# A change to a kernel

A Trainium2 kernel in Tile. Each change is traced through the code before it is run; then its result is given, and at the end why.

## The inputs

From the reference program:

~~~python
D_MODEL = 1024
BATCH = 1
SEQ = 256
DEPTH = 2
NORM_EPS = 1e-6
GLA_HEADS = 4
GLA_DV = D_MODEL // 8
GLA_DK = GLA_DV // 2
GLA_LOWRANK = 16
GLA_TAU = 16.0
GLA_CHUNK = 64
NSA_HEADS = 8
NSA_KV_GROUPS = 2
NSA_HEAD_DIM = D_MODEL // 16
CMP_BLOCK = 32
CMP_STRIDE = 16
CMP_HIDDEN = 4 * NSA_HEAD_DIM
SEL_BLOCK = 64
N_SELECT = 8
WINDOW = 512
Q_BLOCK = 128
D_INNER = 2 * D_MODEL
SSM_HEAD_DIM = 64
SSM_HEADS = D_INNER // SSM_HEAD_DIM
SSM_GROUPS = 4
SSM_STATE = 128
CONV_K = 4
SSM_CHUNK = 64
CONV_CH = D_INNER + 2 * SSM_GROUPS * SSM_STATE
FFN_DENSE = ((8 * D_MODEL // 3 + 127) // 128) * 128
N_EXPERTS = 8
TOP_K = 2
FFN_EXPERT = 7 * D_MODEL // 2
N_EVEN = (DEPTH + 1) // 2
N_ODD = DEPTH // 2
HYB_SPLITS = (GLA_HEADS * GLA_DK, GLA_HEADS * GLA_DK, GLA_HEADS * GLA_DV, GLA_LOWRANK, GLA_HEADS * GLA_DV,
              NSA_HEADS * NSA_HEAD_DIM, 6 * NSA_KV_GROUPS * NSA_HEAD_DIM, 3 * NSA_HEADS)
HYB_IN = sum(HYB_SPLITS)
SSM_SPLITS = (D_INNER, CONV_CH, SSM_HEADS)
~~~

The reference program's inputs, by name, type and shape:

~~~text
x: float32 [1, 256, 1024]
c: float32 [1, 1024]
hyb_norm: float32 [1, 1024]
hyb_mod_w: float32 [1, 1024, 3072]
hyb_mod_b: float32 [1, 3072]
hyb_w_in: float32 [1, 1024, 2856]
gla_gk_up: float32 [1, 16, 256]
gla_gk_bias: float32 [1, 256]
gla_out_norm: float32 [1, 128]
nsa_cmp_pe: float32 [1, 2, 32, 64]
nsa_cmp_w1: float32 [1, 2, 2048, 256]
nsa_cmp_w2: float32 [1, 2, 256, 64]
hyb_w_out: float32 [1, 1024, 1024]
dense_norm: float32 [1, 1024]
dense_mod_w: float32 [1, 1024, 3072]
dense_mod_b: float32 [1, 3072]
dense_w_gu: float32 [1, 1024, 5632]
dense_w_down: float32 [1, 2816, 1024]
ssm_norm: float32 [1, 1024]
ssm_mod_w: float32 [1, 1024, 3072]
ssm_mod_b: float32 [1, 3072]
ssm_w_in: float32 [1, 1024, 5152]
ssm_conv_w: float32 [1, 4, 3072]
ssm_conv_b: float32 [1, 3072]
ssm_dt_bias: float32 [1, 32]
ssm_a_log: float32 [1, 32]
ssm_d: float32 [1, 32]
ssm_gate_norm: float32 [1, 2048]
ssm_w_out: float32 [1, 2048, 1024]
moe_norm: float32 [1, 1024]
moe_mod_w: float32 [1, 1024, 3072]
moe_mod_b: float32 [1, 3072]
moe_router: float32 [1, 1024, 8]
moe_w_gu: float32 [1, 8, 1024, 7168]
moe_w_down: float32 [1, 8, 3584, 1024]
final_norm: float32 [1024]
~~~

## The kernel

This version passes the check below. Parts that the changes do not touch are left out, as marked.

~~~python
from contextlib import ExitStack
import numpy as np
import concourse.bass as bass
import concourse.tile as tile
from concourse import mybir
from concourse._compat import with_exitstack
F32 = mybir.dt.float32
BF16 = mybir.dt.bfloat16
F32R = mybir.dt.float32r
I32 = mybir.dt.int32
AF = mybir.ActivationFunctionType
OP = mybir.AluOpType
AX = mybir.AxisListType
D, T, KD = 1024, 256, 8
EPS = 1e-6
NEG = -1e30
FD = 2816
FE = 3584
NE = 8
NCH = FE // 512
MODS = ("hyb", "dense", "ssm", "moe")
_PC, _pc_w = {}, 0
# ... lines 23 to 33 left out
_CS_EARLY = _CS["gmask"][0]
def _consts():
    i = np.arange(128)
    c = np.zeros((128, _cs_w), np.float32)
    def put(n, a):
        s, w = _CS[n]
        a = np.asarray(a, np.float32)
        c[:a.shape[0], s:s + w] = a.reshape(a.shape[0], w)
# ... lines 42 to 45 left out
    put("iota", np.tile(i, (128, 1)))
    e = np.arange(8)
    put("eprev", np.tile((e[None, :] < e[:, None]).reshape(1, 64), (128, 1)))
# ... lines 49 to 56 left out
    slope = 2.0 ** -(np.arange(8) + 1.0)
# ... lines 58 to 74 left out
def _layout(v):
# ... lines 76 to 78 left out
    def cols(a):
        return a.reshape(-1, 128).T
    def ktile(w, n):
        return w.reshape(w.shape[0] // 128, 128, -1, n).transpose(2, 1, 0, 3)
    def chans(w):
        return ktile(w, 128).reshape(-1, 2, 128, 8, 128).transpose(0, 2, 1, 3, 4)
    pc = np.zeros((128, _pc_w), np.float32)
    def put(n, a):
        s, w = _PC[n]
        pc[:a.shape[0], s:s + w] = a.reshape(a.shape[0], w)
    for m in MODS:
        order = [j * 8 + k for k in range(8) for j in range(2)] + list(range(16, 24))
# ... lines 91 to 108 left out
    put("gon", np.tile(f["gla_out_norm"][0], (128, 1)))
# ... lines 110 to 139 left out
def trunk_kernel(ctx: ExitStack, tc: tile.TileContext, d: dict, out: bass.AP, stop=None):
    nc = tc.nc
    V, S, G, PE = nc.vector, nc.scalar, nc.gpsimd, nc.tensor
    PSUM = bass.MemoryType.PSUM
    act = S.activation
    cst = ctx.enter_context(tc.tile_pool(name="cst", bufs=1))
    raw_p = ctx.enter_context(tc.tile_pool(name="raw", bufs=6))
    hl_p = ctx.enter_context(tc.tile_pool(name="hl", bufs=4))
    sm = ctx.enter_context(tc.tile_pool(name="sm", bufs=2))
    ps_p = ctx.enter_context(tc.tile_pool(name="ps", bufs=2, space=PSUM))
    def pbank(tag):
        return ps_p.tile([128, 512], F32, name=tag, bufs=4 if tag == "pa" else 2)
    x = cst.tile([128, 2, D], F32, name="x")
    cs = cst.tile([128, _CS_EARLY], F32, name="cs")
    pc = cst.tile([128, _pc_w], F32, name="pc")
    scb = cst.tile([128, D], F32, name="scb")
# ... lines 156 to 160 left out
    def P(n):
        s, w = _PC[n]
        return pc[:, s:s + w]
    def K(n):
        s, w = _CS[n]
        return cs[:, s:s + w]
    ident = K("ident")
    rings, turn = [(raw_p, 6)], [0]
    def load(ap):
        ap = ap.rearrange("p a b c -> p (a b c)") if len(ap.shape) == 4 else ap.rearrange("p a b -> p (a b)")
        i = turn[0] % sum(n for _, n in rings)
        turn[0] += 1
        for p, n in rings:
            if i < n:
                break
            i -= n
        r = p.tile([128, 2048], F32, name="raw")
        nc.sync.dma_start(r[:, :ap.shape[1]], ap)
        return r[:, :ap.shape[1]]
    def split(r):
        n = r.shape[1]
        hi = hl_p.tile([128, 1024], F32R, name="wh")
        lo = hl_p.tile([128, 1024], F32R, name="wl")
        S.copy(hi[:, :n], r)
        V.tensor_sub(lo[:, :n], r, hi[:, :n].bitcast(F32))
        return hi[:, :n], lo[:, :n]
    def halves(ap):
        r = load(ap)
        n = r.shape[1] // 2
        for j in range(2):
            yield split(r[:, j * n:(j + 1) * n])
    def by_k(w, n):
        return [t.rearrange("p (k n) -> p k n", k=n) for t in w]
    def mm3(ps, a, b, start, stop, **kw):
        PE.matmul(ps, a[0], b[0], start=start, stop=False, **kw)
        PE.matmul(ps, a[0], b[1], start=False, stop=False, **kw)
        PE.matmul(ps, a[1], b[0], start=False, stop=stop, **kw)
    scT = cst.tile([128, 8], F32, name="scT")
    act(scT, P("cT"), AF.Silu)
    silu_c = act(scb, scb, AF.Silu)
    macc = {m: cst.tile([128, 24], F32, name="mac_" + m) for m in MODS}
    junk_p = ctx.enter_context(tc.tile_pool(name="junk", bufs=1))
    def mod_load(m, j0, j1):
        for j in range(j0, j1):
            r = load(d[m + "_mod"][j])
            for q in range(2):
                jk = junk_p.tile([128, D], BF16, name="junk")
                V.scalar_tensor_tensor(jk, r[:, q * D:(q + 1) * D], 1.0, scb, op0=OP.mult, op1=OP.mult,
                                       accum_out=macc[m][:, 2 * j + q:2 * j + q + 1])
    def mod_cols(m, ks=(0, KD)):
        k0, k1 = 2 * ks[0], 2 * ks[1]
        sh, sc = macc[m][:, k0:k1:2], macc[m][:, k0 + 1:k1:2]
        V.tensor_add(macc[m][:, k0:k1], macc[m][:, k0:k1], P(m + "_b")[:, k0:k1])
        V.scalar_tensor_tensor(sc, sc, 1.0, P(m + "_nw")[:, ks[0]:ks[1]], op0=OP.add, op1=OP.mult)
        return sc, sh
    def mod_gate(m):
        g = cst.tile([128, D], F32, name="gate")
        V.tensor_add(macc[m][:, 16:], macc[m][:, 16:], P(m + "_b")[:, 16:])
        for h in range(2):
            ps = pbank("pc")
            for q in range(4):
                k = 4 * h + q
                PE.matmul(ps[:, q * 128:(q + 1) * 128], macc[m][:, 16 + k:17 + k].to_broadcast([128, 128]), ident,
                          start=True, stop=True)
            S.copy(g[:, h * 512:(h + 1) * 512], ps)
        return g
    def rsqrt_(v, shape, pool=None):
        y = (pool or sm).tile(shape, F32, name="rsy")
        t = (pool or sm).tile(shape, F32, name="rst")
        act(t, v, AF.Ln)
        act(y, t, AF.Exp, scale=-0.5)
        V.tensor_mul(t, y, y)
        V.scalar_tensor_tensor(t, t, -0.5, v, op0=OP.mult, op1=OP.mult)
        V.scalar_tensor_tensor(y, t, 1.5, y, op0=OP.add, op1=OP.mult)
        return y
    def exp_ln_after(ins):
        with tc.issue_after(ins.ins):
            S.preload_act_table_set("natural_log_exp_and_others")
    exp_ln_after(silu_c)
    xss = cst.tile([128, 4], F32, name="xss")
    def x_square(b, hf):
        jk = junk_p.tile([128, D], BF16, name="junk")
        act(jk[:, :512], x[:, b, hf * 512:(hf + 1) * 512], AF.Square, accum_out=xss[:, 2 * b + hf:2 * b + hf + 1])
    def x_rstd(b):
        v = sm.tile([128, 1], F32, name="xv")
        V.tensor_add(v, xss[:, 2 * b:2 * b + 1], xss[:, 2 * b + 1:2 * b + 2])
        V.tensor_scalar(v, v, 1.0 / D, EPS, op0=OP.mult, op1=OP.add)
        return rsqrt_(v, [128, 1])
    act_p = ctx.enter_context(tc.tile_pool(name="act", bufs=1))
    def hpair():
        return (act_p.tile([128, KD, T], F32R, name="hh"), act_p.tile([128, KD, T], F32R, name="hl"))
    def split_act(hi, lo, ps, A=None, B=None):
        n = ps.shape[-1]
        if A is None:
            S.copy(hi, ps)
            V.tensor_sub(lo, ps, hi.bitcast(F32))
            return
        act(hi, ps, AF.Identity, bias=B, scale=A)
        f = sm.tile([128, T], F32, name="hf")
        V.tensor_scalar(f[:, :n], ps, A, B, op0=OP.mult, op1=OP.add)
        V.tensor_sub(lo, f[:, :n], hi.bitcast(F32))
    def x_diag(b, y):
        dg = sm.tile([128, 128], F32, name="dg")
        V.tensor_scalar(dg, ident, y, None, op0=OP.mult)
        return dg
    def norm_T(dg, sink):
        for k in range(KD):
            if k % 2 == 0:
                ps = pbank("pb" if k % 4 else "pc")
            o_ = (k % 2) * T
            for b in range(2):
                PE.matmul(ps[:, o_ + b * 128:o_ + (b + 1) * 128], x[:, b, k * 128:(k + 1) * 128], dg[b],
                          start=True, stop=True)
            sink(k, ps[:, o_:o_ + T])
    def norm_h(m, dg):
        A, B = mod_cols(m)
        h = hpair()
        norm_T(dg, lambda k, ps: split_act(h[0][:, k], h[1][:, k], ps, A[:, k:k + 1], B[:, k:k + 1]))
        return h
    def proj_ch(h, w, ps, m=128):
        w3 = by_k(w, KD)
        for k in range(KD):
            mm3(ps, [t[:, k] for t in w3], [h[0][:, k], h[1][:, k]], k == 0, k == KD - 1)
    def proj_pair(h, ap):
        ps = pbank("pb")
        for j, w in enumerate(halves(ap)):
            proj_ch(h, w, ps[:, j * T:(j + 1) * T])
        return ps
    def proj_first(h, aps):
        ws = [by_k(w, KD) for ap in aps for w in halves(ap)]
        pss = [pbank("pa") for _ in range(4)]
        for k in range(KD):
            for w, ps in zip(ws, pss):
                mm3(ps[:, :T], [t[:, k] for t in w], [h[0][:, k], h[1][:, k]], k == 0, k == KD - 1)
        return pss
    def out_proj(act1, w, pa, first, last, banks=range(4)):
        for i in banks:
            b, hf = divmod(i, 2)
            mm3(pa[i], [t[:, b * 128:(b + 1) * 128] for t in act1],
                [t[:, hf * 512:hf * 512 + 512] for t in w], first, last)
    def out_last(acts, ws, pa, gate, first=False):
        dg = []
        for i in range(4):
# ... lines 304 to 306 left out
            t = sm.tile([128, 512], F32, name="res", bufs=1)
# ... lines 308 to 315 left out
    def resets(pool, p, n, c, name="resets"):
        t = pool.tile([p, n], BF16, name=name)
        G.memset(t, 1.0)
        G.memset(t.rearrange("p (a b) -> p a b", b=c)[:, :, 0:1], 0.0)
        return t
    def neg_softplus(pool, xt, shape, names=("sp_e", "sp_l", "sp_t")):
        e = pool.tile(shape, F32, name=names[0])
        l = pool.tile(shape, F32, name=names[1])
        V.scalar_tensor_tensor(l, xt, -1.0, xt, op0=OP.mult, op1=OP.min)
        act(e, l, AF.Exp)
        act(l, e, AF.Ln, bias=1.0)
        t = pool.tile(shape, F32, name=names[2])
        V.tensor_scalar(t, e, 1.0, -1.0, op0=OP.add, op1=OP.add)
        V.tensor_sub(e, e, t)
        V.tensor_add(l, l, e)
        return l
    def dump():
        for b in range(2):
            nc.sync.dma_start(out[0, b * 128:(b + 1) * 128], x[:, b])
    dgs = []
    for b in range(2):
        for hf in range(2):
            x_square(b, hf)
        dgs.append(x_diag(b, x_rstd(b)))
    h = hpair()
    with ExitStack() as hx:
        hp = hx.enter_context(tc.tile_pool(name="hyb", bufs=1))
        hw = hx.enter_context(tc.tile_pool(name="hybw", bufs=2))
        hc = hp.tile([128, _cs_w - _CS_EARLY], F32, name="hc")
        nc.sync.dma_start(hc, d["cs"][:, _CS_EARLY:])
        def KH(n):
            s, w = _CS[n]
            return hc[:, s - _CS_EARLY:s - _CS_EARLY + w]
        xnT = [hp.tile([128, 4, T], F32, name=n) for n in ("mbh", "mbl")]
        def keep(k, ps):
            if k % 2:
                S.copy(xnT[k // 4][:, k % 4], ps)
            else:
                V.tensor_copy(xnT[k // 4][:, k % 4], ps)
        norm_T(dgs, keep)
        pt4 = [pbank("pa") for _ in range(4)]
        pc4 = [pbank(t) for t in ("pb", "pc", "pb", "pc")]
        for k in range(KD):
            mod_load("hyb", k, k + 1)
            A, B = mod_cols("hyb", (k, k + 1))
            split_act(h[0][:, k], h[1][:, k], xnT[k // 4][:, k % 4], A, B)
            for j, w in enumerate(halves(d["w_k"][k])):
                if j == 0:
                    for i in range(8):
                        mm3(pc4[i // 2][:, (i % 2) * T:(i % 2 + 1) * T], [t[:, i * 128:(i + 1) * 128] for t in w],
                            [h[0][:, k], h[1][:, k]], k == 0 and i % 2 == 0, k == KD - 1, skip_group_check=True)
                else:
                    for i in range(4):
                        mm3(pt4[i], [t[:, k, (i % 2) * 128:(i % 2 + 1) * 128] for t in h],
                            [t[:, (i // 2) * 512:(i // 2 + 1) * 512] for t in w], k == 0, k == KD - 1)
        cmpT = hp.tile([128, 2, T], F32, name="cmpT")
        kT = hp.tile([128, 2, T], F32, name="kT")
        qbT = hp.tile([128, 4, T], F32, name="qbT")
        qa = hp.tile([128, 2, T], F32, name="qa")
        ka = hp.tile([128, 2, T], F32, name="ka")
        f2 = lambda t: t.rearrange("p a b -> p (a b)")
        dsts = [(qa, 0.125), (ka, 1.0)]
        for t, ps in zip((cmpT, kT), pc4):
            S.copy(f2(t), ps)
        V.tensor_scalar(f2(qbT[:, 0:2]), pc4[2], 0.125, None, op0=OP.mult)
        act(f2(qbT[:, 2:4]), pc4[3], AF.Copy, scale=0.125)
        vtok = hp.tile([128, 2, 256], F32, name="vtok")
        sig = hp.tile([128, 2, 24], F32, name="sig")
        lrT = hp.tile([16, T], F32, name="lrT")
        va = hp.tile([128, 2, 512], F32, name="va")
        ra = hp.tile([128, 2, 512], F32, name="ra")
        def chan(c):
            ps = pbank("pa")
            for j, w in enumerate(halves(d["w_ch"][c])):
                proj_ch(h, w, ps[:, j * T:(j + 1) * T])
            t, sc = dsts[c]
            act(f2(t), ps, AF.Copy, scale=sc)
        def toks(src, done, extra=0):
            pt = [pbank("pa") for _ in range(2)]
            pe = pbank("pa") if extra else None
            for i in range(2):
                for j, w in enumerate(halves(src[i])):
                    w3 = by_k(w, 2)
                    m = w3[0].shape[2] - extra
                    for q in range(2):
                        k = 4 * i + 2 * j + q
                        for b in range(2):
                            mm3(pt[b][:, :m], [t[:, k, b * 128:(b + 1) * 128] for t in h],
                                [t[:, q, :m] for t in w3], k == 0, k == KD - 1)
                        if extra:
                            mm3(pe[:extra, :T], [t[:, q, m:] for t in w3], [t[:, k] for t in h],
                                k == 0, k == KD - 1)
                yield
            done(pt, pe)
        def sm_done(pt, pe):
            for b in range(2):
                S.copy(vtok[:, b], pt[b][:, :256])
                act(sig[:, b], pt[b][:, 256:280], AF.Exp, scale=-1.0)
            V.tensor_scalar(sig, sig, 1.0, None, op0=OP.add)
            V.reciprocal(sig, sig)
            S.copy(lrT, pe[:16, :T])
        for b in range(2):
            V.tensor_copy(va[:, b], pt4[b])
            last = act(ra[:, b], pt4[2 + b], AF.Silu)
        exp_ln_after(last)
        r8 = ra.rearrange("p b (h v) -> p (b h) v", h=4)
        V.tensor_mul(r8, r8, P("gon")[:, None, :].to_broadcast([128, 8, 128]))
        kcT = hp.tile([128, 15], F32, name="kcT")
        vcb = hp.tile([128, 4, 128], F32, name="vcb")
        dup = KH("dup").rearrange("p (g m) -> p g m", g=2)
        cw2 = P("cw2").rearrange("p (a t n) -> p a t n", a=2, t=2)
        blk = hp.tile([128, 16, 2, 16], F32, name="blk")
        G.memset(blk, 0.0)
        def compress(a):
            w1 = [load(d["cw1"][a, e]).rearrange("p (j n) -> p j n", j=8) for e in range(2)]
            pd = pbank("pc")
            for g in range(2):
                PE.matmul(pd[:, g * T:(g + 1) * T], dup[:, g], cmpT[:, a], start=True, stop=True)
                sh = hw.tile([128, T], F32, name="sh")
                S.copy(sh[:64], pd[:64, g * T:(g + 1) * T])
                S.copy(sh[64:, 0:T - 1], pd[64:, g * T + 1:(g + 1) * T])
                for e in range(2):
                    win = sh[:, 16 * e:16 * e + 240].rearrange("p (n s) -> p s n", s=16)
                    pe2 = P("pe")[:, 16 * a + 8 * e:16 * a + 8 * e + 8]
                    V.tensor_add(blk[:, 8 * e:8 * e + 8, g, :15], win[:, 0:16:2],
                                 pe2[:, :, None].to_broadcast([128, 8, 15]))
            yield
            ph = pbank("pc")
            for j in range(16):
                q = 32 * (j % 4)
                PE.matmul(ph[q:q + 32, :256], blk[:, j].rearrange("p g n -> p (g n)"), w1[j // 8][:, j % 8],
                          start=j < 4, stop=j >= 12)
            part = hw.tile([128, 256], F32, name="sh")
            S.copy(part, ph[:, :256])
            pz = pbank("pc")
            for t in range(2):
                PE.matmul(pz[:, t * 32:(t + 1) * 32], part[:, t * 128:(t + 1) * 128], KH("sel32"),
                          start=True, stop=True)
            xs = hw.tile([128, 64], F32, name="gx")
            u = hw.tile([128, 64], F32, name="gu")
            V.tensor_copy(xs, pz[:, :64])
            V.tensor_mul(u, xs, xs)
            V.tensor_scalar(u, u, 0.044715, 1.0, op0=OP.mult, op1=OP.add)
            V.tensor_mul(u, u, xs)
            act(u, u, AF.Exp, scale=-2.0 * (2.0 / np.pi) ** 0.5)
            V.tensor_scalar(u, u, 1.0, None, op0=OP.add)
            V.reciprocal(u, u)
            V.tensor_mul(xs, xs, u)
            yield
            hid = xs.rearrange("p (t g n) -> p t g n", t=2, g=2)[:, :, :, :15]
            pk = pbank("pc")
            if a == 0:
                for g in range(2):
                    for t in range(2):
                        PE.matmul(pk[g * 64:(g + 1) * 64, :15], cw2[:, 0, t], hid[:, t, g], start=t == 0, stop=t == 1)
                V.tensor_copy(kcT, pk[:, :15])
            else:
                vc = hw.tile([128, 128], F32, name="vc", bufs=1)
                for g in range(2):
                    for t in range(2):
                        PE.matmul(pk[:15, g * 64:(g + 1) * 64], hid[:, t, g], cw2[:, 1, t], start=t == 0, stop=t == 1)
                V.tensor_copy(vc[:15], pk[:15, :128])
                pv = pbank("pc")
                PE.matmul(pv[:, :128], KH("sel16")[:15], vc[:15], start=True, stop=True)
                V.tensor_mul(vcb, KH("bmask").rearrange("p (r m) -> p r m", r=4),
                             pv[:, None, :128].to_broadcast([128, 4, 128]))
            yield
        cpT = hp.tile([128, T], F32, name="cpT")
        def cmp_branch():
            pcs = [pbank("pc")[:, :128].rearrange("p (q r n) -> p q r n", q=2, r=4) for g in range(2)]
            for q in range(2):
                for r in range(4):
                    for g in range(2):
                        PE.matmul(pcs[g][:, q, r, :15], qbT[g * 64:(g + 1) * 64, r, q * 128:(q + 1) * 128],
                                  kcT[g * 64:(g + 1) * 64], start=True, stop=True)
            cp = hp.tile([128, 16, 16], F32, name="cp")
            q2 = lambda t: t.rearrange("p (q h) n -> p q h n", q=2)
            V.memset(cp, 0.0)
            for g in range(2):
                V.tensor_add(q2(cp)[:, :, 4 * g:4 * g + 4, :15], pcs[g][:, :, :, :15],
                             q2(KH("cbias").rearrange("p (q n) -> p q n", q=16))[:, :, 4 * g:4 * g + 4, :15])
            cm = hp.tile([128, 16], F32, name="cm")
            V.tensor_reduce(cm, cp[:, :, :15], axis=AX.X, op=OP.max)
            V.tensor_scalar(cm, cm, -1e29, None, op0=OP.max)
            V.tensor_sub(cp[:, :, :15], cp[:, :, :15], cm[:, :, None].to_broadcast([128, 16, 15]))
            act(cp[:, :, :15], cp[:, :, :15], AF.Exp)
            yield
            V.tensor_reduce(cm, cp[:, :, :15], axis=AX.X, op=OP.add)
            V.tensor_scalar(cm, cm, 1e-20, None, op0=OP.max)
            V.reciprocal(cm, cm)
            V.tensor_mul(cm.rearrange("p (q h) -> p q h", q=2), cm.rearrange("p (q h) -> p q h", q=2),
                         sig.rearrange("p q (h j) -> p q h j", j=3)[:, :, :, 0])
            V.tensor_mul(cp[:, :, :15], cp[:, :, :15], cm[:, :, None].to_broadcast([128, 16, 15]))
            pct = pbank("pc")
            for q in range(2):
                PE.transpose(pct[:, q * 128:(q + 1) * 128], cp[:, 8 * q:8 * q + 8].rearrange("p h n -> p (h n)"),
                             ident)
            S.copy(cpT, pct[:, :T])
        dist = [KH("dist0"), KH("dist")]
        def scores(hd):
            g, r = divmod(hd, 4)
            slope = 2.0 ** -(hd + 1.0)
            pr = [hw.tile([128, 2, 128 * (q + 1)], F32, name=f"pr{q}") for q in range(2)]
            nm = hw.tile([128, 2, 2], F32, name="nm")
            sd = hw.tile([128, 2, 2], F32, name="sd")
            for q in range(2):
                n = 128 * (q + 1)
                pss = pbank("pb")[:, :2 * n].rearrange("p (a n) -> p a n", a=2)
                PE.matmul(pss, qbT[g * 64:(g + 1) * 64, r, q * 128:(q + 1) * 128],
                          kT[g * 64:(g + 1) * 64, :, :n], start=True, stop=True)
                V.scalar_tensor_tensor(pr[q], dist[q][:, None, :].to_broadcast([128, 2, n]), -slope, pss,
                                       op0=OP.mult, op1=OP.subtract)
                V.tensor_reduce(nm[:, q], pr[q], axis=AX.X, op=OP.min)
                for a in range(2):
                    act(pr[q][:, a], pr[q][:, a], AF.Exp, bias=nm[:, q, a:a + 1], scale=-1.0,
                        accum_out=sd[:, q, a:a + 1])
            V.reciprocal(sd, sd)
            return pr, sd
        def values(hd, prsd, po):
            pr, sd = prsd
            g, r = divmod(hd, 4)
            V.tensor_mul(sd, sd, sig[:, :, hd * 3 + 1:hd * 3 + 3])
            for q in range(2):
                for a in range(2):
                    act(pr[q][:, a], pr[q][:, a], AF.Copy, scale=sd[:, q, a:a + 1])
            for a in range(2):
                pt = pbank("pc")
                PE.transpose(pt[:, :128], pr[0][:, a], ident)
                PE.transpose(pt[:, 128:256], pr[1][:, a, :128], ident)
                PE.transpose(pt[:, 256:384], pr[1][:, a, 128:], ident)
                tT = hw.tile([128, 384], F32, name="tT")
                S.copy(tT, pt[:, :384])
                v = vtok.rearrange("p b (a m) -> p b a m", a=2)[:, :, a, g * 64:(g + 1) * 64]
                PE.matmul(po[g * 64:(g + 1) * 64, :T], v[:, 0], tT[:, :T], start=a == 0, stop=False,
                          skip_group_check=True)
                PE.matmul(po[g * 64:(g + 1) * 64, 128:T], v[:, 1], tT[:, T:], start=False, stop=False,
                          skip_group_check=True)
        def heads():
            order = [g * 4 + r for r in range(4) for g in range(2)]
            pr = scores(order[0])
            yield
            po, done = None, None
            def finish(r, po):
                PE.matmul(po[:, :T], vcb[:, r], cpT, start=False, stop=True, skip_group_check=True)
                split_act(mb[0][:, r], mb[1][:, r], po[:, :T])
            for i, hd in enumerate(order):
                nxt = scores(order[i + 1]) if i < 7 else None
                if i % 2 == 0:
                    po = pbank("pa")
                values(hd, pr, po)
                pr = nxt
                if i % 2:
                    if done:
                        finish(*done)
                    done = hd % 4, po
                yield
            finish(*done)
        ma = []
        def gla():
            pg = pbank("pb")
            for t in range(2):
                PE.matmul(pg[:, t * T:(t + 1) * T], P("gkup")[:16, t * 128:(t + 1) * 128], lrT, start=True, stop=True)
            gx = hw.tile([128, 512], F32, name="glx", bufs=1)
            for t in range(2):
                act(gx[:, t * T:(t + 1) * T], pg[:, t * T:(t + 1) * T], AF.Identity, bias=P("gkb")[:, t:t + 1])
            l = neg_softplus(hp, gx, [128, 512])
            yield
            V.scalar_tensor_tensor(gx, gx, 0.0, l, op0=OP.min, op1=OP.subtract)
            cum = hp.tile([128, 8, 64], F32, name="sp_t")
            V.tensor_tensor_scan(f2(cum), resets(hp, 128, 512, 64), gx, 0.0, op0=OP.mult, op1=OP.add)
            eb = hp.tile([128, 2, T], F32, name="eb")
            ex = hp.tile([128, 512], F32, name="sp_e")
            act(f2(eb), f2(cum), AF.Exp, scale=1.0 / 16)
            act(ex, f2(cum), AF.Exp, scale=-1.0 / 16)
            en = hp.tile([128, 8, 64], F32, name="sp_l")
            V.tensor_sub(en, cum[:, :, 63:64].to_broadcast([128, 8, 64]), cum)
            act(en, en, AF.Exp, scale=1.0 / 16)
            yield
            ke = en.rearrange("p a b -> p (a b)").rearrange("p (t n) -> p t n", t=2)
            V.tensor_mul(f2(ke), f2(ka), f2(ke))
            V.tensor_mul(f2(ka), f2(ka), ex)
            V.tensor_mul(qa, qa, eb)
            pkt = pbank("pb")
            for b in range(2):
                for t in range(2):
                    PE.transpose(pkt[:, (2 * b + t) * 128:(2 * b + t + 1) * 128], ke[:, t, b * 128:(b + 1) * 128],
                                 ident)
            kt = hp.tile([128, 2, 2, 128], F32, name="kt")
            S.copy(kt.rearrange("p b t n -> p (b t n)"), pkt)
            yield
            st = [None] + [hp.tile([128, 2, 128], F32, name=f"st{n}") for n in range(1, 4)]
            for n in range(3):
                pr_ = slice((n % 2) * 64, (n % 2) * 64 + 64)
                pkv = pbank("pb")
                for t in range(2):
                    PE.matmul(pkv[:, t * 256:(t + 1) * 256], kt[pr_, n // 2, t],
                              va[pr_, n // 2, t * 256:(t + 1) * 256], start=True, stop=True)
                for t in range(2):
                    for p in range(2):
                        pp = slice(64 * p, 64 * p + 64)
                        src = pkv[pp, t * 256 + p * 128:t * 256 + (p + 1) * 128]
                        if n == 0:
                            V.tensor_copy(st[1][pp, t], src)
                        else:
                            V.scalar_tensor_tensor(st[n + 1][pp, t], st[n][pp, t], eb[pp, t, 64 * n + 63:64 * n + 64],
                                                   src, op0=OP.mult, op1=OP.add)
                yield
            gm = KH("gmask").bitcast(I32)
            gss = hp.tile([128, 8], F32, name="gss")
            og = ra.rearrange("p b (h v) -> p b h v", h=4)
            for b in range(2):
                bs = slice(b * 128, (b + 1) * 128)
                at = hw.tile([128, 2, 2, 128], F32, name="at", bufs=1)
                G.memset(at, 0.0)
                pat = [pbank("pb")[:, :256].rearrange("p (t n) -> p t n", t=2) for _ in range(2)]
                for t in range(2):
                    for p in range(2):
                        pp = slice(64 * p, 64 * p + 64)
                        PE.matmul(pat[p][:, t], ka[pp, t, bs], qa[pp, t, bs], start=True, stop=True)
                pos = []
                for p in range(2):
                    pp = slice(64 * p, 64 * p + 64)
                    V.copy_predicated(at[:, p], gm[:, None, :].to_broadcast([128, 2, 128]), pat[p])
                    po = pbank("pc")[:, :256].rearrange("p (t n) -> p t n", t=2)
                    pos.append(po)
                    for t in range(2):
                        hd = 2 * t + p
                        PE.matmul(po[:, t], at[:, p, t], va[:, b, hd * 128:(hd + 1) * 128], start=True, stop=False,
                                  skip_group_check=True)
                        for n in range(max(1, 2 * b), 2 * b + 2):
                            oo = slice((n % 2) * 64, (n % 2) * 64 + 64)
                            PE.matmul(po[oo, t], qa[pp, t, n * 64:(n + 1) * 64], st[n][pp, t], start=False,
                                      stop=False, skip_group_check=True)
                        jk = junk_p.tile([128, D], BF16, name="junk")
                        act(jk[:, :128], po[:, t], AF.Square, accum_out=gss[:, 4 * b + hd:4 * b + hd + 1])
                yield
                gb = gss[:, 4 * b:4 * b + 4]
                V.tensor_scalar(gb, gb, 1.0 / 128, EPS, op0=OP.mult, op1=OP.add)
                gy = rsqrt_(gb, [128, 4])
                for hd in range(4):
                    V.scalar_tensor_tensor(og[:, b, hd], pos[hd % 2][:, hd // 2], gy[:, hd:hd + 1],
                                           ra[:, b, hd * 128:(hd + 1) * 128], op0=OP.mult, op1=OP.mult)
                yield
            ma.extend(hpair())
            for hd in range(4):
                pt_ = pbank("pb")
                for b in range(2):
                    PE.transpose(pt_[:, b * 128:(b + 1) * 128], og[:, b, hd], ident)
                split_act(ma[0][:, hd], ma[1][:, hd], pt_[:, :T])
                yield
        gate = cst.tile([128, D], F32, name="gate")
        def mods():
            for m, c in [("hyb", 4), ("hyb", 5)] + [("dense", c) for c in range(4)]:
                ps = pbank("pa")
                for e in range(2):
                    r = load(d[m + "_modT"][c, e])
                    for q in range(4):
                        k = 4 * e + q
                        PE.matmul(ps[32 * q:32 * q + 32], scT[:, k:k + 1].to_broadcast([128, 32]),
                                  r[:, q * 512:(q + 1) * 512], start=e == 0, stop=e == 1)
                part = hw.tile([128, 512], F32, name="part", bufs=1)
                S.copy(part, ps)
                pz = pbank("pc")
                one = KH("sel32")[:, 0:1]
                if c < 4:
                    for t in range(4):
                        PE.matmul(pz[:, t:t + 1], part[:, t * 128:(t + 1) * 128], one, start=True, stop=True)
                    V.tensor_copy(macc[m][:, 4 * c:4 * c + 4], pz[:, :4])
                else:
                    PE.matmul(pz, one.to_broadcast([128, 128]), part, start=True, stop=False, skip_group_check=True)
                    for t in range(4):
                        k = 4 * c + t
                        PE.matmul(pz[:, t * 128:(t + 1) * 128], P(m + "_b")[:, k:k + 1].to_broadcast([128, 128]),
                                  ident, start=False, stop=True, skip_group_check=True)
                    S.copy(gate[:, (c - 4) * 512:(c - 3) * 512], pz)
                yield
        mb = [hp.tile([128, 4, T], F32R, name=n) for n in ("mbh", "mbl")]
        steps = dict(s=toks(d["w_sm"], sm_done, 16), k=compress(0), u=compress(1), b=cmp_branch(), h=heads(),
                     g=gla(), m=mods())
        for st_ in "k h s m s k s u h g m 0 u k g m h u 1 m b h b g m h g m h g m h g m h g m h g m h g m h g m".split():
            if st_.isdigit():
                chan(int(st_))
            else:
                next(steps[st_], None)
        for st_ in "hgm":
            for _ in steps[st_]:
                pass
        pa = [pbank("pa") for _ in range(4)]
        for i in (2, 3):
            for j, w in enumerate(halves(d["w_out"][i])):
                k = 2 * i + j
                out_proj((mb[0][:, k - 4], mb[1][:, k - 4]), w, pa, k == 4, False)
        ws = [w for i in range(2) for w in halves(d["w_out"][i])]
        dgs = out_last([(ma[0][:, k], ma[1][:, k]) for k in range(4)], ws, pa, gate)
        dgs = [g[1] for g in dgs]
    if stop == "hyb":
        return dump()
    rings.append((ctx.enter_context(tc.tile_pool(name="raw2", bufs=2)), 2))
    h = norm_h("dense", dgs)
    with ExitStack() as dx:
        dp = dx.enter_context(tc.tile_pool(name="dns", bufs=3))
        last = [None]
        def swiglu(g, u):
            sg = dp.tile([128, T], F32, name="sg")
            last[0] = act(sg, g, AF.Silu)
            a = dp.tile([128, T], F32, name="a")
            V.tensor_mul(a, sg, u)
            ah = dp.tile([128, T], F32R, name="ah", bufs=6)
            al = dp.tile([128, T], F32R, name="al", bufs=6)
            S.copy(ah, a)
            V.tensor_sub(al, a, ah.bitcast(F32))
            return ah, al
        def gate_up(f):
            ps = proj_pair(h, d["d_gu"][f])
            return swiglu(ps[:, :T], ps[:, T:])
        pss = proj_first(h, [d["d_gu"][0], d["d_gu"][1]])
        acts = [swiglu(pss[2 * f][:, :T], pss[2 * f + 1][:, :T]) for f in range(2)]
        acts += [gate_up(2), gate_up(3)]
        pa = [pbank("pa") for _ in range(4)]
        for j in range(9):
            for q, w in enumerate(halves(d["d_dn"][j])):
                out_proj(acts[2 * j + q], w, pa, j == 0 and q == 0, False)
            for f in (2 * j + 4, 2 * j + 5):
                if f < 22:
                    acts.append(gate_up(f))
            if j < 2:
                mod_load("dense", 8 + 2 * j, 10 + 2 * j)
            else:
                mod_load("ssm", 2 * j - 4, 2 * j - 2) if j < 8 else mod_load("moe", 0, 4)
        exp_ln_after(last[0])
        gate = mod_gate("dense")
        ws = [w for j in (9, 10) for w in halves(d["d_dn"][j])]
        dgs = [g[1] for g in out_last(acts[18:], ws, pa, gate)]
    if stop == "dense":
        return dump()
    h = norm_h("ssm", dgs)
    gate = mod_gate("ssm")
    with ExitStack() as sx:
        sp = sx.enter_context(tc.tile_pool(name="ssm", bufs=1))
        sw = sx.enter_context(tc.tile_pool(name="ssmw", bufs=2))
        pdt = pbank("pb")
        proj_ch(h, split(load(d["s_dt"])), pdt[:32, :T], 32)
        dx_ = sw.tile([32, T], F32, name="sq")
        act(dx_, pdt[:32, :T], AF.Identity, bias=P("dtb")[:32])
        l = neg_softplus(sw, dx_, [32, T], ("fo", "fo", "seg"))
        dtv = sw.tile([32, T], F32, name="sq")
        V.scalar_tensor_tensor(dtv, dx_, 0.0, l, op0=OP.max, op1=OP.add)
        ea = sp.tile([32, 1], F32, name="ea")
        act(ea, P("alog")[:32], AF.Exp)
        V.tensor_scalar(dx_, dtv, ea, -1.0, op0=OP.mult, op1=OP.mult)
        cum = sp.tile([32, T], F32, name="cum")
        V.tensor_tensor_scan(cum, resets(sw, 32, T, 128, "seg"), dx_, 0.0, op0=OP.mult, op1=OP.add)
        dtd = sw.tile([32, 128], F32, name="ms", bufs=1)
        act(dtd, cum[:, :128], AF.Exp, bias=cum[:, 127:128], scale=-1.0)
        V.tensor_mul(dtd, dtd, dtv[:, :128])
        pk = pbank("pc")
        for i, s in enumerate((dtv[:, :128], dtv[:, 128:], cum[:, :128], cum[:, 128:], dtd)):
            PE.transpose(pk[:, 32 * i:32 * i + 32], s, ident[:32, :32])
        tk = sp.tile([128, 5, 32], F32, name="tk")
        S.copy(tk.rearrange("p a h -> p (a h)"), pk[:, :160])
        cw = P("cw").rearrange("p (c k) -> p c k", k=4)
        def conv(acc, ps, c):
            act(acc, ps, AF.Identity, bias=P("cb")[:, c:c + 1], scale=cw[:, c, 3:4])
            for i in (1, 2, 3):
                V.scalar_tensor_tensor(acc[:, i:], ps[:, :T - i], cw[:, c, 3 - i:4 - i], acc[:, i:],
                                       op0=OP.mult, op1=OP.add)
        parts = {}
        def s_proj(g):
            xbc = sw.tile([128, 6, T], F32, name="xbc")
            zs = sw.tile([128, 4, T], F32, name="zs", bufs=1)
            parts[g] = xbc, zs
            cs_ = (16 + g, 20 + g, 4 * g, 4 * g + 1, 4 * g + 2, 4 * g + 3)
            for i in range(3):
                if g == 0 and i < 2:
                    if i == 0:
                        pss = proj_first(h, [d["s_in"][0], d["s_in"][1]])
                    pq = [pss[2 * i][:, :T], pss[2 * i + 1][:, :T]]
                else:
                    ps = pbank("pa")
                    for j, w in enumerate(halves(d["s_in"][5 * g + i])):
                        proj_ch(h, w, ps[:, j * T:(j + 1) * T])
                    pq = [ps[:, :T], ps[:, T:]]
# ... lines 798 to 801 left out
            for i in range(2):
                ps = pbank("pa")
                pz.append(ps)
                for j, w in enumerate(halves(d["s_in"][5 * g + 3 + i])):
                    proj_ch(h, w, ps[:, j * T:(j + 1) * T])
                if i == 1:
# ... lines 808 to 813 left out
        def s_core(g):
# ... lines 815 to 819 left out
            cbm = sw.tile([128, 3, 128], F32, name="cbm", bufs=1)
            V.tensor_mul(cbm[:, 0], pcb[:, :128], tri)
            V.tensor_mul(cbm[:, 1], pcb[:, T:T + 128], tri)
            S.copy(cbm[:, 2], pcb[:, 128:T])
            xd = sw.tile([128, 3, 512], F32, name="xd", bufs=1)
            def x_tok(c):
                px = pbank("pc")
                for j in range(4):
                    PE.transpose(px[:, j * 128:(j + 1) * 128], xT[:, j, c * 128:(c + 1) * 128], ident)
                for o_, i in ((c, c),) + (((2, 4),) if c == 0 else ()):
                    V.tensor_mul(xd[:, o_].rearrange("p (h n) -> p h n", h=8),
                                 px.rearrange("p (h n) -> p h n", h=8),
                                 tk[:, i, 8 * g:8 * g + 8, None].to_broadcast([128, 8, 64]))
            def cums(j):
                pcu = pbank("pb")
                for e in range(2):
                    hh = 8 * g + 2 * j + e
                    PE.matmul(pcu[:, e * T:(e + 1) * T], ident[:32, hh:hh + 1].to_broadcast([32, 128]), cum,
                              start=True, stop=True)
                return pcu
# ... lines 840 to 844 left out
            for j in range(4):
                h0 = 8 * g + 2 * j
                sg = sw.tile([128, 2, 2, 128], F32, name="seg")
                for e in range(2):
                    for c in range(2):
                        act(sg[:, e, c], pcu[:, e * T + c * 128:e * T + (c + 1) * 128], AF.Relu,
                            bias=tk[:, 2 + c, h0 + e:h0 + e + 1], scale=-1.0)
                fo = sw.tile([128, 2, 128], F32, name="fo")
                act(fo, pcu.rearrange("p (e n) -> p e n", e=2)[:, :, 128:], AF.Exp)
                act(sg, sg, AF.Exp, scale=-1.0)
                if j < 3:
                    pcu = cums(j + 1)
                V.tensor_mul(sg.rearrange("p e c n -> p e (c n)"), sg.rearrange("p e c n -> p e (c n)"),
                             cbm[:, 0:2].rearrange("p c n -> p (c n)")[:, None, :].to_broadcast([128, 2, 256]))
                V.tensor_mul(fo, fo, cbm[:, 2:3].to_broadcast([128, 2, 128]))
                yield
                py = pbank("pc")
                for e in range(2):
                    o_, cc = slice(64 * e, 64 * e + 64), slice(128 * j + 64 * e, 128 * j + 64 * e + 64)
                    PE.matmul(py[o_, :128], xd[:, 0, cc], sg[:, e, 0], start=True, stop=True)
                    PE.matmul(py[o_, 128:T], xd[:, 1, cc], sg[:, e, 1], start=True, stop=False)
                    PE.matmul(py[o_, 128:T], xd[:, 2, cc], fo[:, e], start=False, stop=True)
                V.scalar_tensor_tensor(y[:, j], xT[:, j], P("dsk")[:, 4 * g + j:4 * g + j + 1], py[:, :T],
                                       op0=OP.mult, op1=OP.add)
                V.tensor_mul(y[:, j], y[:, j], zs[:, j])
            pms = pbank("pc")
            for j in range(4):
                sq = sw.tile([128, T], F32, name="sq")
                act(sq, y[:, j], AF.Square)
                PE.matmul(pms[:, :T], K("ones"), sq, start=j == 0, stop=j == 3)
            ms = sw.tile([128, T], F32, name="ms", bufs=1)
            V.tensor_scalar(ms, pms[:, :T], 1.0 / 512, EPS, op0=OP.mult, op1=OP.add)
            ry = rsqrt_(ms, [128, T], sp)
            yield
            if g < 3:
                yh = sw.tile([128, 4, T], F32R, name="yh", bufs=3)
                yl = sw.tile([128, 4, T], F32R, name="yl", bufs=3)
            else:
                yh, yl = hpair()
            for j in range(4):
                V.scalar_tensor_tensor(y[:, j], y[:, j], P("sgn")[:, 4 * g + j:4 * g + j + 1], ry,
                                       op0=OP.mult, op1=OP.mult)
                S.copy(yh[:, j], y[:, j])
                V.tensor_sub(yl[:, j], y[:, j], yh[:, j].bitcast(F32))
            ys.append([(yh[:, j], yl[:, j]) for j in range(4)])
        ys = []
        for _ in s_proj(0):
            pass
        for g in range(4):
            gens = [s_core(g)] + ([s_proj(g + 1)] if g < 3 else [])
            while gens:
                for q in list(gens):
# ... lines 897 to 899 left out
        pa = [pbank("pa") for _ in range(4)]
# ... lines 901 to 908 left out
    with ExitStack() as mx:
        mp = mx.enter_context(tc.tile_pool(name="moe", bufs=1))
        mw = mx.enter_context(tc.tile_pool(name="moew", bufs=2))
        A, B = mod_cols("moe")
        gate = mod_gate("moe")
        xnh = mp.tile([128, 2, D], F32R, name="xnh")
        xnl = mp.tile([128, 2, D], F32R, name="xnl")
        acc = mp.tile([128, 2, D], F32, name="acc")
        hT = mw.tile([128, KD, T], F32, name="gh", bufs=1)
        def to_hT(k, ps):
            if k % 2:
                V.tensor_scalar(hT[:, k], ps, A[:, k:k + 1], B[:, k:k + 1], op0=OP.mult, op1=OP.add)
            else:
                act(hT[:, k], ps, AF.Identity, bias=B[:, k:k + 1], scale=A[:, k:k + 1])
# ... lines 923 to 933 left out
        L = mp.tile([128, 2, 8], F32, name="L")
        V.tensor_copy(L, plg3)
        c1 = mw.tile([128, 2, 8, 8], F32, name="sg")
        c2 = mw.tile([128, 2, 8, 8], F32, name="sg")
        Li = L[:, :, :, None].to_broadcast([128, 2, 8, 8])
        Lj = L[:, :, None, :].to_broadcast([128, 2, 8, 8])
        V.tensor_tensor(c1, Lj, Li, op=OP.is_gt)
        V.tensor_tensor(c2, Lj, Li, op=OP.is_equal)
# ... lines 942 to 944 left out
        rk = mp.tile([128, 2, 8], F32, name="rk")
        V.tensor_reduce(rk, c1, axis=AX.X, op=OP.add)
        f0 = mp.tile([128, 2, 8], F32, name="f0")
        f1 = mp.tile([128, 2, 8], F32, name="f1")
        V.tensor_scalar(f0, rk, 0.0, None, op0=OP.is_equal)
        V.tensor_scalar(f1, rk, 1.0, None, op0=OP.is_equal)
        v0 = mp.tile([128, 4, 2], F32, name="v0")
        tm = mp.tile([128, 2, 8], F32, name="tm")
# ... lines 953 to 960 left out
        ge = mp.tile([128, 2, 8], F32, name="ge")
        mk = mp.tile([128, 2, 8], F32, name="mk")
# ... lines 963 to 972 left out
        po_ = mp.tile([128, 2, 8], F32, name="po_")
        V.tensor_copy(po_.rearrange("p b e -> p (b e)"), pp[:, :16])
        mxc = mp.tile([128, 1], F32, name="mxc")
        V.tensor_reduce(mxc, pp[:, 16:24], axis=AX.X, op=OP.max)
        mxi = mp.tile([128, 1], I32, name="mxi")
        V.tensor_copy(mxi, mxc)
        gs = mp.tile([128, 8], F32, name="gs")
        iota = K("iota")
        def gather(pr):
            sl = mw.tile([128, 2, 2, 128], F32R, name="sl", bufs=1)
# ... lines 983 to 986 left out
            if pr % 2:
                gh = mw.tile([128, KD, 256], F32R, name="gh", bufs=1)
                gl = mw.tile([128, KD, 256], F32R, name="gl", bufs=1)
# ... lines 990 to 1003 left out
            stT = mw.tile([128, 2, 2, 128], F32R, name="stT")
# ... lines 1005 to 1012 left out
        def gate_up(e, c, hg):
# ... lines 1014 to 1023 left out
            sg = mw.tile([128, 512], F32, name="sg")
# ... lines 1025 to 1029 left out
        def down(e, c, a, py):
# ... lines 1031 to 1033 left out
            ah = mw.tile([128, 512], F32R, name="ah")
            al = mw.tile([128, 512], F32R, name="al")
# ... lines 1036 to 1043 left out
        def scatter(e, py, stT):
            for n in range(2):
                ns = slice(n * 512, (n + 1) * 512)
                yh = mw.tile([128, 512], F32R, name="yh", bufs=1)
                yl = mw.tile([128, 512], F32R, name="yl", bufs=1)
# ... lines 1049 to 1058 left out
        hg, prev, py = None, None, None
# ... lines 1060 to 1072 left out
        pe_, pc_, pa_, py_, st_ = prev
# ... lines 1074 to 1076 left out
        with tc.If(nmax > 128):
            with tc.For_i(0, NE, 1) as e:
                s2 = mp.tile([128, 2, 128], F32, name="s2")
# ... lines 1080 to 1082 left out
                gx = mw.tile([128, KD, 128], F32, name="gh", bufs=1)
# ... lines 1084 to 1093 left out
                s2t = mw.tile([128, 2, 128], F32, name="s2t", bufs=1)
# ... lines 1095 to 1100 left out
                for c in range(NCH):
# ... lines 1102 to 1108 left out
                    sg = mw.tile([128, 512], F32, name="sg")
# ... lines 1110 to 1114 left out
                    at = mw.tile([128, 512], F32, name="sg")
# ... lines 1116 to 1123 left out
                for n in range(2):
                    ns = slice(n * 512, (n + 1) * 512)
                    yo = mw.tile([128, 512], F32, name="sg")
# ... lines 1127 to 1147 left out
def kernel(**inputs):
    import concourse.bacc as _bacc
    from concourse.bass_utils import run_bass_kernel_spmd as _run
    arrays = _layout(inputs)
    nc = _bacc.Bacc("TRN2", target_bir_lowering=False, num_devices=1)
    aps = {k: nc.dram_tensor(f"in_{k}_dram", a.shape, mybir.dt.from_np(a.dtype), kind="ExternalInput").ap()
           for k, a in arrays.items()}
    out = nc.dram_tensor("out_0_dram", (1, T, D), F32, kind="ExternalOutput").ap()
    with tile.TileContext(nc) as tc:
        trunk_kernel(tc, aps, out)
    r = _run(nc, [{f"in_{k}_dram": a for k, a in arrays.items()}], core_ids=[0])
    return r.results[0]["out_0_dram"]
~~~

## The check

Each version is built for the chip and then run in the instruction-level simulator with its race detector on. The run must end, and the outputs must be finite and agree with the reference within bounds. A version can fail by a data race, a semaphore race, a deadlock, NaN or inf, wrong values, a read of memory that it has not written, or a refusal by the build. The simulator fills memory that was never written with NaN and refuses most reads of bytes that still belong to an earlier tile. Tile gives a tile its slot at its first write; tiles of one tag take their slots in the order in which the code first writes them, while other ready work may be reordered; a deadlock over slots is found when the kernel is built.

## Change 1, to the kernel above

~~~diff
--- before.py
+++ after.py
@@ -512,62 +512,60 @@
                              ident)
             S.copy(cpT, pct[:, :T])
         dist = [KH("dist0"), KH("dist")]
-        def scores(hd):
-            g, r = divmod(hd, 4)
-            slope = 2.0 ** -(hd + 1.0)
-            pr = [hw.tile([128, 2, 128 * (q + 1)], F32, name=f"pr{q}") for q in range(2)]
-            nm = hw.tile([128, 2, 2], F32, name="nm")
-            sd = hw.tile([128, 2, 2], F32, name="sd")
+        def scores(r):
+            pr = [[hw.tile([128, 2, 128 * (q + 1)], F32, name=f"pr{q}{g}") for g in range(2)] for q in range(2)]
+            nm = hw.tile([128, 2, 2, 2], F32, name="nm")
+            sd = hw.tile([128, 2, 2, 2], F32, name="sd")
             for q in range(2):
                 n = 128 * (q + 1)
-                pss = pbank("pb")[:, :2 * n].rearrange("p (a n) -> p a n", a=2)
-                PE.matmul(pss, qbT[g * 64:(g + 1) * 64, r, q * 128:(q + 1) * 128],
-                          kT[g * 64:(g + 1) * 64, :, :n], start=True, stop=True)
-                V.scalar_tensor_tensor(pr[q], dist[q][:, None, :].to_broadcast([128, 2, n]), -slope, pss,
-                                       op0=OP.mult, op1=OP.subtract)
-                V.tensor_reduce(nm[:, q], pr[q], axis=AX.X, op=OP.min)
-                for a in range(2):
-                    act(pr[q][:, a], pr[q][:, a], AF.Exp, bias=nm[:, q, a:a + 1], scale=-1.0,
-                        accum_out=sd[:, q, a:a + 1])
+                pss = [pbank("pb")[:, :2 * n].rearrange("p (a n) -> p a n", a=2) for _ in range(2)]
+                for g in range(2):
+                    PE.matmul(pss[g], qbT[g * 64:(g + 1) * 64, r, q * 128:(q + 1) * 128],
+                              kT[g * 64:(g + 1) * 64, :, :n], start=True, stop=True)
+                for g in range(2):
+                    V.scalar_tensor_tensor(pr[q][g], dist[q][:, None, :].to_broadcast([128, 2, n]),
+                                           -2.0 ** -(4 * g + r + 1.0), pss[g], op0=OP.mult, op1=OP.subtract)
+                    V.tensor_reduce(nm[:, q, g], pr[q][g], axis=AX.X, op=OP.min)
+                    for a in range(2):
+                        act(pr[q][g][:, a], pr[q][g][:, a], AF.Exp, bias=nm[:, q, g, a:a + 1], scale=-1.0,
+                            accum_out=sd[:, q, g, a:a + 1])
             V.reciprocal(sd, sd)
-            return pr, sd
-        def values(hd, prsd, po):
-            pr, sd = prsd
-            g, r = divmod(hd, 4)
-            V.tensor_mul(sd, sd, sig[:, :, hd * 3 + 1:hd * 3 + 3])
-            for q in range(2):
-                for a in range(2):
-                    act(pr[q][:, a], pr[q][:, a], AF.Copy, scale=sd[:, q, a:a + 1])
+            V.tensor_mul(sd, sd, sig.rearrange("p q (g r j) -> p q g r j", g=2, r=4)[:, :, :, r, 1:])
+            for g in range(2):
+                for q in range(2):
+                    for a in range(2):
+                        act(pr[q][g][:, a], pr[q][g][:, a], AF.Copy, scale=sd[:, q, g, a:a + 1])
+            return pr
+        def values(pr, po):
             for a in range(2):
-                pt = pbank("pc")
-                PE.transpose(pt[:, :128], pr[0][:, a], ident)
-                PE.transpose(pt[:, 128:256], pr[1][:, a, :128], ident)
-                PE.transpose(pt[:, 256:384], pr[1][:, a, 128:], ident)
-                tT = hw.tile([128, 384], F32, name="tT")
-                S.copy(tT, pt[:, :384])
-                v = vtok.rearrange("p b (a m) -> p b a m", a=2)[:, :, a, g * 64:(g + 1) * 64]
-                PE.matmul(po[g * 64:(g + 1) * 64, :T], v[:, 0], tT[:, :T], start=a == 0, stop=False,
-                          skip_group_check=True)
-                PE.matmul(po[g * 64:(g + 1) * 64, 128:T], v[:, 1], tT[:, T:], start=False, stop=False,
-                          skip_group_check=True)
+                tT = []
+                for g in range(2):
+                    pt = pbank("pc")
+                    PE.transpose(pt[:, :128], pr[0][g][:, a], ident)
+                    PE.transpose(pt[:, 128:256], pr[1][g][:, a, :128], ident)
+                    PE.transpose(pt[:, 256:384], pr[1][g][:, a, 128:], ident)
+                    tT.append(hw.tile([128, 384], F32, name="tT"))
+                    S.copy(tT[g], pt[:, :384])
+                v = vtok.rearrange("p b (a g m) -> p b a g m", a=2, g=2)[:, :, a]
+                for b, o_, i in ((0, slice(0, T), slice(0, T)), (1, slice(128, T), slice(T, 384))):
+                    for g in range(2):
+                        PE.matmul(po[g * 64:(g + 1) * 64, o_], v[:, b, g], tT[g][:, i], start=a == 0 and b == 0,
+                                  stop=False, skip_group_check=True)
         def heads():
-            order = [g * 4 + r for r in range(4) for g in range(2)]
-            pr = scores(order[0])
+            pr = scores(0)
             yield
-            po, done = None, None
+            done = None
             def finish(r, po):
                 PE.matmul(po[:, :T], vcb[:, r], cpT, start=False, stop=True, skip_group_check=True)
                 split_act(mb[0][:, r], mb[1][:, r], po[:, :T])
-            for i, hd in enumerate(order):
-                nxt = scores(order[i + 1]) if i < 7 else None
-                if i % 2 == 0:
-                    po = pbank("pa")
-                values(hd, pr, po)
+            for r in range(4):
+                nxt = scores(r + 1) if r < 3 else None
+                po = pbank("pa")
+                values(pr, po)
                 pr = nxt
-                if i % 2:
-                    if done:
-                        finish(*done)
-                    done = hd % 4, po
+                if done:
+                    finish(*done)
+                done = r, po
                 yield
             finish(*done)
         ma = []
@@ -673,7 +671,7 @@
                         k = 4 * e + q
                         PE.matmul(ps[32 * q:32 * q + 32], scT[:, k:k + 1].to_broadcast([128, 32]),
                                   r[:, q * 512:(q + 1) * 512], start=e == 0, stop=e == 1)
-                part = hw.tile([128, 512], F32, name="part", bufs=1)
+                part = hw.tile([128, 512], F32, name="at", bufs=1)
                 S.copy(part, ps)
                 pz = pbank("pc")
                 one = KH("sel32")[:, 0:1]
@@ -692,7 +690,7 @@
         mb = [hp.tile([128, 4, T], F32R, name=n) for n in ("mbh", "mbl")]
         steps = dict(s=toks(d["w_sm"], sm_done, 16), k=compress(0), u=compress(1), b=cmp_branch(), h=heads(),
                      g=gla(), m=mods())
-        for st_ in "k h s m s k s u h g m 0 u k g m h u 1 m b h b g m h g m h g m h g m h g m h g m h g m h g m".split():
+        for st_ in "k s m s k s h u m g 0 u k g m u 1 h m b b g m h g m g h g m g h g g g g g g g".split():
             if st_.isdigit():
                 chan(int(st_))
             else:
~~~

### Trace

1. Hunks in order.
- `scores(r)`: takes both heads of a pair. Tags `pr00`, `pr01`, `pr10`, `pr11` replace `pr0`, `pr1`. `nm` and `sd` become [128,2,2,2]. Two `pb` banks are taken per `q`. The `sig` multiply and the Copy scaling move in here.
- `values(pr, po)`: two `pc` banks and two `tT` tiles per `a`. The `po` matmuls alternate `g`.
- `heads()`: five sections plus a tail, where it had nine.
- `part` in `mods` moves to tag `at`, bufs=1, shared with `at` in `gla`.
- The step string is reordered.

2. Are the new indices right? `sd` is (q, g, a). `sig` viewed as `"p q (g r j)"` with g=2, r=4, j=3 puts (g, r, j) at column 12g+3r+j, which is hd*3+j for hd=4g+r. `[:, :, :, r, 1:]` is therefore the old `hd*3+1:hd*3+3`. For r=3, g=1 the columns are 22 and 23 of 24, in range. The operands have three free dims, as `q2(cp)[:, :, 4 * g:4 * g + 4, :15]` has in the same kind of op. The slope `-2.0 ** -(4 * g + r + 1.0)` binds the power first: g=0, r=0 gives -0.5, and g=1, r=3 gives -2^-8. These equal the old `-slope`.

3. `vtok` viewed as `"p b (a g m)"` with m = 256/4 = 64 puts (a, g) at 128a+64g, the old `g * 64` inside half `a`. In the `values` loop, b=0 uses `po[.., 0:256]` with `tT[0:256]`, and b=1 uses `po[.., 128:256]` with `tT[256:384]`, the same pairs as before. The transposes still fill 0:128, 128:256 and 256:384.

4. Do the accumulation bits survive the interleaving? At a=0, b=0 there is `start` for g=0 (partitions 0-63) and then for g=1 (64-127). The Trainium skill's PSUM page says a first_mm clears the bank only on the quadrants written, so g=1's start clears quadrants 2-3 and leaves 0-1. Each covers columns 0:256, so b=1, all of a=1 and `finish` (`start=False`, 128 partitions, 256 columns) add. Writing one bank from two column tiles touches disjoint partitions. All four have K=128, so no different row tiles meet in that bank.

5. In `scores`, K=64 at partitions 0-63 and 64-127 makes two row tiles. Could they write one bank together? `pss` holds two separate `pbank("pb")` tiles, each up to 2*256*4 = 2048 bytes, one bank. The outputs are in different banks. The vector op reads only `pss[g]` from PSUM; `dist` is in SBUF and both SBUF starts are partition 0.

6. Softmax: `nm[:, q, g]` is written by the reduce before the Exp reads it. For each g and q both `a` columns of `sd` get an accumulator, eight in all, before `V.reciprocal(sd, sd)`. The Copy scaling then reads the finished `sd`. No byte is read unwritten.

7. `scores` now reads `sig`. Who wrote it first? `toks` yields once per `i`, so the third `s` runs `sm_done`. The new string starts k1 s1 m1 s2 k2 s3 h1, so `sig` and `vtok` are written before h1 in code order. h2 runs `scores(1)` and `values` for r=0. h3 first calls `finish(0)`, which needs `vcb` (u3) and `cpT` (b2). The order is u3, 1, h2, m4, b1, b2, g3, m5, h3, so both are earlier. `kcT` from k3 precedes b1. `chan(0)` and `chan(1)` precede g3, which first reads `ka` and `qa`. `lrT` from s3 precedes g1.

8. Step counts: `gla` yields 1+1+1+3+4+4 = 14 times and the string has 14 `g`. The h sections are h1 (`scores(0)`) and h2..h5 for r=0..3; the drain runs `finish(3)`. Seven `m` finish the six mods.

9. Slots. `pr??`, bufs=2: h2 writes set 1 while set 0 lives. h3's `scores(2)` needs set 0, whose last readers are h2's transposes, earlier. h4's `scores(3)` needs set 1, read in h3. `nm` and `sd` end inside `scores`. `tT`, bufs=2: a=1, g=0 needs the a=0, g=0 tile, whose matmuls precede. `pb`: the q=1 pair waits on vector reads of the q=0 pair, which precede; no `gla` bank of `pb` outlives a section. `pa`: s1..s3 hold three and m1 one, four in all. After h2 one `po` is held; h3 takes a second, then `finish(0)` releases the first. `mods` and `chan` never exceed four with these.

10. `pc`: `gla` section 7 (b=0) fills both banks as `pos`, read again in section 8. Between them comes h5, whose `pt` needs a `pc`. Is this a cycle? Section 8 needs `gss` (Square in 7), `rsy` and `rst` in `sm`, and `ra`; none comes from h5. h5's `nxt` is None, so it issues no vector work that section 8 would need to follow through a slot. `finish(2)` uses `po` and `vcb`, not `pc`. The vector reads of section 8 are ready work that may go ahead of the blocked transposes, so the wait has an exit. Sections 9 and 10 now have nothing between them.

11. Tag `at`: `part` is [128,512] F32, 2048 bytes; `at` is 2*2*128*4 = 2048 bytes. Both have bufs=1. `part` is read only within its own `m` section, and `at` only within sections 7 and 9. m6, the last `part`, precedes g5, so the two never overlap in code order. `S.copy(part, ps)` fills all 128 partitions from four 32-partition outputs; `G.memset(at, 0.0)` fills the other. No stale read and no crossed wait.

12. Held raw loads: k1 takes two for `w1`, then s1, m1 and s2 take 1+2+1, six in total before k2, which fits bufs=6. u1 takes 2, then m2 2 and `0` 1 before u2, five. `blk` is read in k2 before u1 rewrites it.

13. Space: `pr` goes from 2*(1024+2048) = 6144 to 12288 bytes, and `part` gives back 2048, so net +4096 per partition; `nm` and `sd` grow by at most bytes of padding. The visible `hw` tiles come to about 23 KB and `hp` without `hc` about 52.6 KB. With `raw` 49152, `hl` 32768, `act` 16384 and the rest, about 198.5 KB stand against about 212,800. The widths of `cs`, `pc` and `hc` are in left-out lines, so the total cannot be formed exactly. The uses seen suggest roughly 13 KB, which would just fit. This stays the open risk.

14. Weighing: indices, accumulation bits, write order and slots all close. The riskiest new access is the `sig` read in `scores`, closed by h1 standing after the third `s`. The held `pos` banks around h5 are closed by section 8 not depending on h5. What remains is a tight but apparently sufficient SBUF total. The forecast is a pass.

Verdict before the run: it passes the check (chance of passing: 82 in 100).

### Result

The version passed the check.

## Why change 1 passed

A near version read memory that it had not written, or went out of bounds:

~~~text
RuntimeError: Attempt to read data for sbuf tensor sig_648 (id: 111) accessed memory that's uninitialized
~~~

From that version to this one:

~~~diff
--- before.py
+++ after.py
@@ -691,5 +691,5 @@
         steps = dict(s=toks(d["w_sm"], sm_done, 16), k=compress(0), u=compress(1), b=cmp_branch(), h=heads(),
                      g=gla(), m=mods())
-        for st_ in "k h s m s k s u h g m 0 u k g m h u 1 m b h b g m h g m h g m h g m h g m h g m h g m h g m".split():
+        for st_ in "k s m s k s h u m g 0 u k g m u 1 h m b b g m h g m g h g m g h g g g g g g g".split():
             if st_.isdigit():
                 chan(int(st_))
~~~

The riskiest move is the gate multiply. It used to open `values`, reached at the second `h`. Now `V.tensor_mul(sd, sd, sig.rearrange(...)[:, :, :, r, 1:])` sits in `scores`, so the first `h`, which runs `scores(0)`, already reads `sig`.

The only writers of `sig` are the lines of `sm_done`. `toks` yields once for each of its two values of `i`, so `sm_done` runs on the third `s`. The new string begins `k s m s k s h`: three `s` stand before the first `h`, and the Exp, the add and the reciprocal on `sig` are traced ahead of the read.

The near version differs only in that string. It begins `k h s m s k s u h`, so `scores(0)` is traced before any `s`. No writer exists yet for the read to depend on, and the run stopped with `sbuf tensor sig_648 ... accessed memory that's uninitialized`. The kernel before the change kept the same early `h` safely, because its first section ran only the old `scores`, without `sig`; its second `h` follows the third `s`.

The rule comes from code and message together: a dependency is recorded only on accesses already traced, and the simulator refuses a read of unwritten bytes such as this one. On a chip the same early read would take whatever bytes the slot held, so the gates could be wrong; not run.

The trace in hindsight. The forecast was right. Step 7 decided it: it asked who writes `sig` before the moved read and counted three `s` before the first `h`, which is the difference the near version lacks. Recounted, the string has 14 `g`, seven `m` and five `h`. The visible `hw` tiles, `nm` and `sd` aside, sum to 23040 bytes, and `pr` less `part` adds 4096.

Step 13 rested on left-out widths of `cs`, `pc` and `hc`, with a guess of 13 KB; the build settles that the total fits. Step 10 left the scheduler to pass the blocked transposes of the fifth `h`; the build settles that no slot deadlock arises.

To carry over. When a read moves into an earlier section of generators driven by a step string, count the yields of the generator that writes those bytes and check that its writing section stands before the first step that now reads them.
